# A change to a kernel

A Trainium2 kernel in Tile for eight cores. Each change is traced through the code before it is run; then its result is given, and at the end why.

## The inputs

From the reference program:

~~~python
D_MODEL = 1024
BATCH = 1
SEQ = 512
DEPTH = 1
DEC_BATCH = 1
DEC_SEQ = 256
PAST_LEN = 128
N_META = 16
N_ATT_HEADS = 8
ATT_DH = 64
ATT_DV = 2 * ATT_DH
ATT_QK = N_ATT_HEADS * 2 * ATT_DH
ATT_V = N_ATT_HEADS * ATT_DV
Q_BLOCK = 128
NUM_BUCKETS = 32
MAX_DISTANCE = 128
SSM_HEADS = 16
SSM_HEADDIM = 64
SSM_INNER = SSM_HEADS * SSM_HEADDIM
SSM_GROUPS = 2
SSM_STATE = 64
SSM_CONV = 7
SSM_CONV_DIM = SSM_INNER + 2 * SSM_GROUPS * SSM_STATE
CHUNK = 128
D_MIX = ATT_V + SSM_INNER
D_IN_PROJ = 2 * ATT_QK + ATT_V + SSM_INNER + SSM_CONV_DIM + 2 * SSM_HEADS
D_FF = 2816
EPS = 1e-6
kernel_name = "hymba_diffattn_ssd_macaron_encoder"
_first_inputs = setup_float32
_narrow_inputs = setup_float32
~~~

The reference program's inputs, by name, type and shape, before any split over the cores:

~~~text
x_prompt: bfloat16 [1, 512, 1024]
x_sample: bfloat16 [1, 256, 1024]
meta_tokens: bfloat16 [16, 1024]
ffn1_norm_w: bfloat16 [1, 1024]
ffn1_w_gate: bfloat16 [1, 1024, 2816]
ffn1_w_up: bfloat16 [1, 1024, 2816]
ffn1_w_down: bfloat16 [1, 2816, 1024]
mix_norm_w: bfloat16 [1, 1024]
w_in: bfloat16 [1, 1024, 5408]
rel_bias: bfloat16 [32, 8]
lambda_q1: bfloat16 [1, 64]
lambda_k1: bfloat16 [1, 64]
lambda_q2: bfloat16 [1, 64]
lambda_k2: bfloat16 [1, 64]
attn_subln_w: bfloat16 [1, 128]
conv_w: bfloat16 [1, 7, 1280]
conv_b: bfloat16 [1, 1280]
dt_bias_fwd: bfloat16 [1, 16]
dt_bias_bwd: bfloat16 [1, 16]
a_log_fwd: bfloat16 [1, 16]
a_log_bwd: bfloat16 [1, 16]
ssm_d: bfloat16 [1, 16]
ssm_norm_w: bfloat16 [1, 1024]
w_out: bfloat16 [1, 2048, 1024]
ffn2_norm_w: bfloat16 [1, 1024]
ffn2_w_gate: bfloat16 [1, 1024, 2816]
ffn2_w_up: bfloat16 [1, 1024, 2816]
ffn2_w_down: bfloat16 [1, 2816, 1024]
final_norm_w: bfloat16 [1024]
~~~

## The kernel

This version passes the check below.

~~~python
import numpy as np
import concourse.bass as bass
import concourse.tile as tile
from concourse import mybir
from concourse.kernels.custom_comms import mesh
BF = mybir.dt.bfloat16
F32 = mybir.dt.float32
ALU = mybir.AluOpType
ACT = mybir.ActivationFunctionType
G = [list(range(8))]
C8 = ("core_a", "core_b", "hbm")
EPS = 1e-6
KT = 8
NR = 100
NP, NO = 64, 36
FJ = (128, 128, 96)
VW = 1056
VOFF = 528
def input_shard_spec():
    s = {
        "rel_bias": (None, C8),
        "x_prompt": (None, C8, None),
    }
    for f in ("ffn1", "ffn2"):
        s[f + "_w_gate"] = (None, None, C8)
        s[f + "_w_up"] = (None, None, C8)
    for n in ("dt_bias_fwd", "dt_bias_bwd", "a_log_fwd", "a_log_bwd", "ssm_d"):
        s[n] = (None, C8)
    return s
def _bucket_onehot():
    j = np.arange(VW)
    rel = j - VOFF
    n = np.abs(rel)
    nf = np.maximum(n, 1).astype(np.float32)
    large = 8 + (np.log(nf / np.float32(8)) / np.float32(np.log(16.0)) * np.float32(8)).astype(np.int32)
    th = [8, 12, 16, 23, 32, 46, 64, 91]
    large = np.zeros_like(n)
    for i, t in enumerate(th):
        large = np.where(n >= t, 8 + i, large)
    large = np.minimum(large, 15)
    b = np.where(rel > 0, 16, 0) + np.where(n < 8, n, large)
    oh = np.zeros((32, VW), np.float32)
    oh[b, j] = 1.0
    return oh
def kernel(tc, ins, outs):
    with tc.manual_schedule(engines={mybir.EngineType.Activation}):
        _body(tc, ins, outs)
def _body(tc, ins, outs):
    import contextlib
    import ml_dtypes
    nc = tc.nc
    bf = ml_dtypes.bfloat16
    eye = np.eye(128, dtype=np.float32)
    tri = np.triu(np.ones((128, 128), np.float32))
    cst = np.concatenate([eye, tri, tri.T, eye[::-1]], 1).astype(bf)
    cst_d = nc.inline_tensor(cst, name="cst_tab")
    oh_d = nc.inline_tensor(_bucket_onehot().astype(bf), name="oh_tab")
    vrow_d = nc.dram_tensor("vrow", [1, VW], BF)
    V, S, P_, T = nc.vector, nc.scalar, nc.gpsimd, nc.tensor
    LNEXP, SILU = "natural_log_exp_and_others", "silu_and_others"
    SYNC = mybir.DependencyInfo(mybir.DependencyClass.Sync, mybir.DependencyReason.DATA)
    def after(a, b, why="pace the weight loads"):
        tc.add_manual_dep(a.ins, b.ins.name, SYNC, reason=why)
    with contextlib.ExitStack() as es:
        cp = es.enter_context(tc.sbuf_pool(name="const", bufs=1))
        wp = es.enter_context(tc.sbuf_pool(name="wts", bufs=1))
        ap = es.enter_context(tc.sbuf_pool(name="acts", bufs=1))
        tp = es.enter_context(tc.sbuf_pool(name="tmp", bufs=2))
        ps = es.enter_context(tc.psum_pool(name="ps", bufs=1))
        NB = {"big": 2, "a": 2, "b": 1, "c": 1}
        def psum(tag, shape, dt=F32):
            return ps.tile(shape, dt, tag=tag, name="p_" + tag, bufs=NB[tag])
        x0 = tp.tile([NR, 1024], BF, tag="hw", name="x0", bufs=1)
        xs, me = ins["x_sample"][0], ins["meta_tokens"]
        pid_s = nc.sync.partition_id()
        nc.scalar.dma_start(out=x0[0:NP, :], in_=ins["x_prompt"][0])
        off = nc.s_assert_within(pid_s * 36 * (pid_s > 0) - 32 * (pid_s > 0), 0, 220)
        d0 = nc.sync.dma_start(out=x0[NP:NR, :], in_=xs[bass.ds(off, 36), :], cond=pid_s > 0)
        for p0, p1, srcr in ((64, 80, me[:, :]), (80, 96, me[:, :]), (96, 100, xs[0:4, :])):
            d1 = nc.sync.dma_start(out=x0[p0:p1, :], in_=srcr, cond=pid_s == 0)
            tc.declare_no_dep(d1.ins, d0.ins, reason="the two loads run on different cores")
        cs = cp.tile([128, 512], BF, name="cs")
        nc.scalar.dma_start(out=cs[:], in_=cst_d[:, :])
        ident, triu, tril, flip = (cs[:, 128 * i : 128 * i + 128] for i in range(4))
        rA = cp.tile([41, 128], BF, name="rA")
        for i, n in enumerate(("ffn1_norm_w", "mix_norm_w", "ffn2_norm_w", "final_norm_w", "ssm_norm_w")):
            w = ins[n][:] if n == "final_norm_w" else ins[n][0]
            nc.scalar.dma_start(out=rA[8 * i : 8 * i + 8, :], in_=w.rearrange("(k p) -> k p", p=128))
        nc.scalar.dma_start(out=rA[40:41, :], in_=ins["attn_subln_w"][:, :])
        S.preload_act_table_set(LNEXP)
        ones = cp.tile([128, 128], BF, name="ones")
        V.memset(ones[:], 1.0)
        epsT = cp.tile([128, 1], F32, name="epsT")
        V.memset(epsT[:], EPS)
        wg, wu, wd = {}, {}, {}
        def load_gu(f, hold=None):
            wg[f] = wp.tile([128, KT, 352], BF, tag="wg", name="wg" + f)
            wu[f] = wp.tile([128, KT, 352], BF, tag="wu", name="wu" + f)
            r = []
            for w, n in ((wg[f], "_w_gate"), (wu[f], "_w_up")):
                for h in range(2):
                    r.append(
                        nc.sync.dma_start(
                            out=w[:, 4 * h : 4 * h + 4, :],
                            in_=ins[f + n][0].rearrange("(k p) f -> p k f", p=128)[:, 4 * h : 4 * h + 4, :],
                        )
                    )
            return r
        def load_wd(f, j):
            fj = FJ[j]
            if j == 0:
                wd[f] = []
            w = wp.tile([fj, 8, 1024], BF, tag="wd%d" % j, name="wd%d" % j)
            wd[f].append(w)
            src = ins[f + "_w_down"][0].rearrange("(r f) d -> f r d", r=8)
            return [
                nc.sync.dma_start(
                    out=w[:, 2 * q : 2 * q + 2, :], in_=src[128 * j : 128 * j + fj, 2 * q : 2 * q + 2, :]
                )
                for q in range(4)
            ]
        def chain(dmas, depth=2):
            for a, b in zip(dmas[depth:], dmas[:-depth]):
                after(a, b)
        gu1 = load_gu("ffn1")
        hT = ap.tile([128, KT, NR], F32, name="hT")
        px = psum("b", [128, KT, NR], BF)
        for k in range(KT):
            T.transpose(px[:, k, :], x0[:, 128 * k : 128 * k + 128], ident[0:NR, 0:NR])
        V.tensor_copy(hT[:], px[:])
        pr = psum("c", [128, 41], BF)
        T.transpose(pr[:], rA[:], ident[0:41, 0:41])
        cA = cp.tile([128, 41], F32, name="cA")
        V.tensor_copy(cA[:], pr[:])
        n1w, n2w, n3w, n4w, snw = (cA[:, 8 * i : 8 * i + 8] for i in range(5))
        slw08 = cp.tile([128, 1], F32, name="slw08")
        V.tensor_scalar(slw08[:], cA[:, 40:41], 1.0 - (0.8 - 0.6), None, ALU.mult)
        def rsqrt_mean(dst, src, n, eps=None):
            S.activation(dst, src, ACT.Ln, bias=epsT[:] if eps is None else eps, scale=1.0 / n)
            S.activation(dst, dst, ACT.Exp, scale=-0.5)
        marks = {}
        def rms_gather(hT, wcol):
            sq = tp.tile([128, KT, NR], BF, tag="sq", name="sq", bufs=1)
            hw_ = tp.tile([128, KT, NR], F32, tag="hw", name="hw", bufs=1)
            ss = psum("a", [128, NR])
            for h in range(2):
                sl = slice(4 * h, 4 * h + 4)
                S.activation(sq[:, sl, :], hT[:, sl, :], ACT.Square)
                V.tensor_tensor(hw_[:, sl, :], hT[:, sl, :], wcol[:, sl].unsqueeze(2).to_broadcast([128, 4, NR]), ALU.mult)
                for k in range(4 * h, 4 * h + 4):
                    T.matmul(ss[:], lhsT=ones[:], rhs=sq[:, k, :], start=k == 0, stop=k == KT - 1)
            rs = tp.tile([128, NR], F32, tag="rs", name="rs")
            rsqrt_mean(rs[:], ss[:], 1024)
            res = []
            for nm, c0, n in (("P", 0, NP), ("O", NP, NO)):
                mine = tp.tile([128, KT, n], BF, tag="mine" + nm, name="mine", bufs=1)
                m_ = V.tensor_tensor(
                    mine[:], hw_[:, :, c0 : c0 + n], rs[:, c0 : c0 + n].unsqueeze(1).to_broadcast([128, KT, n]), ALU.mult
                )
                u = ap.tile([128, KT, 8, n], BF, tag="uT" + nm, name="uT")
                mesh.tile_mesh_allgather_device(
                    tc, u[:], mine[:], "R p k c -> S p k R c", replica_groups=G, stream="ag" + nm
                )
                res.append(u)
            marks["mine"] = m_
            return res
        def uP(u, k):
            return u[0][:, k].rearrange("p r c -> p (r c)")
        def uO(u, k):
            return u[1][:, k].rearrange("p r c -> p (r c)")
        def ffn(f, u, hT, next_set, hook=None):
            hrs = []
            first = {}
            for j, fj in enumerate(FJ):
                hid = tp.tile([128, 8, NR], BF, tag="hid", name="hid")
                for uX, c0, n, tg, tu in ((uP, 0, NP, "a", "b"), (uO, NP, NO, "a", "c")):
                    pg = psum(tg, [128, 8, n])
                    pu = psum(tu, [128, 8, n])
                    for pt, w in ((pg, wg[f]), (pu, wu[f])):
                        for k in range(KT):
                            m = T.matmul(
                                pt[0:fj],
                                lhsT=w[:, k, 128 * j : 128 * j + fj],
                                rhs=uX(u, k),
                                start=k == 0,
                                stop=k == KT - 1,
                            )
                            first.setdefault((j, c0), m)
                    sg = tp.tile([128, 8, n], F32, tag="sg%d" % n, name="sg", bufs=1)
                    S.activation(sg[0:fj], pg[0:fj], ACT.Silu)
                    V.tensor_tensor(hid[0:fj, :, c0 : c0 + n], sg[0:fj], pu[0:fj], ALU.mult)
                hr = ap.tile([128, 8, NR], BF, tag="hr%d" % j, name="hr")
                mesh.tile_mesh_alltoall_device(tc, hr[0:fj], hid[0:fj], replica_groups=G, stream="a2a%d" % j)
                hrs.append(hr)
            S.preload_act_table_set(next_set)
            if hook:
                hook(first)
            acc = [psum("big", [128, 4, NR]) for i in range(2)]
            for j, fj in enumerate(FJ):
                for b in range(2):
                    for r in range(8):
                        for m in range(4 * b, 4 * b + 4):
                            T.matmul(
                                acc[b][:, m % 4, :],
                                lhsT=wd[f][j][:, r, 128 * m : 128 * m + 128],
                                rhs=hrs[j][0:fj, r, :],
                                start=(j == 0 and r == 0 and m % 4 == 0),
                                stop=(j == 2 and r == 7),
                                skip_group_check=True,
                            )
            for i in range(2):
                V.scalar_tensor_tensor(
                    hT[:, 4 * i : 4 * i + 4, :], acc[i][:], 0.5, hT[:, 4 * i : 4 * i + 4, :], ALU.mult, ALU.add
                )
        u = rms_gather(hT, n1w)
        gidx = pid_s // 4
        win = wp.tile([128, KT, 772], BF, name="win")
        wsrc = ins["w_in"][0].rearrange("(k p) f -> p k f", p=128)
        pieces = [
            (pid_s * 128 + 2048, 128, 640),
            (pid_s * 2 + 5376, 2, 768),
            (pid_s * 2 + 5392, 2, 770),
            (gidx * 64 + 5120, 64, 512),
            (gidx * 64 + 5248, 64, 576),
            (pid_s * 128 + 4096, 128, 384),
            (pid_s * 128 + 3072, 128, 256),
            (pid_s * 128 + 1024, 128, 128),
            (pid_s * 128, 128, 0),
        ]
        QC, KC, ZC, XC, BCC, VC = 0, 128, 256, 384, 512, 640
        wo = wp.tile([128, 16, 1024], BF, tag="wo", name="wo")
        wd1 = load_wd("ffn1", 0)
        after(wd1[0], marks["mine"])
        after(wd1[1], marks["mine"])
        prm = cp.tile([128, 8], BF, name="prm")
        small = []
        for i, n in enumerate(("dt_bias_fwd", "dt_bias_bwd", "a_log_fwd", "a_log_bwd")):
            small.append(nc.sync.dma_start(out=prm[:, 2 * i : 2 * i + 2], in_=ins[n][:, :].to_broadcast([128, 2])))
        dskb = cp.tile([128, 1], BF, name="dskb")
        for h in range(2):
            small.append(
                nc.sync.dma_start(out=dskb[64 * h : 64 * h + 64, :], in_=ins["ssm_d"][:, h : h + 1].to_broadcast([64, 1]))
            )
        lamb = cp.tile([128, 4, 64], BF, name="lamb")
        for i, n in enumerate(("lambda_q1", "lambda_k1", "lambda_q2", "lambda_k2")):
            small.append(nc.sync.dma_start(out=lamb[:, i, :], in_=ins[n][:, :].to_broadcast([128, 64])))
        prf = cp.tile([128, 8], F32, name="prf")
        V.tensor_copy(prf[:], prm[:])
        dsk = cp.tile([128, 1], F32, name="dsk")
        V.tensor_copy(dsk[:], dskb[:])
        Am = cp.tile([128, 4], F32, name="Am")
        S.activation(Am[:], prf[:, 4:8], ACT.Exp)
        lam = cp.tile([128, 1], F32, name="lam")
        lsum = cp.tile([128, 2], F32, name="lsum")
        lj = cp.tile([128, 64], F32, name="lj")
        for i in range(2):
            V.tensor_tensor_reduce(
                out=lj[:], in0=lamb[:, 2 * i, :], in1=lamb[:, 2 * i + 1, :], scale=1.0, scalar=0.0,
                op0=ALU.mult, op1=ALU.add, accum_out=lsum[:, i : i + 1],
            )
        lex = cp.tile([128, 2], F32, name="lex")
        S.activation(lex[:], lsum[:], ACT.Exp)
        V.tensor_tensor(lam[:], lex[:, 1:2], lex[:, 0:1], ALU.subtract)
        V.tensor_scalar(lam[:], lam[:], -(0.8 - 0.6), None, ALU.add)
        lm = cp.tile([128, 1], F32, name="lm")
        il = cp.tile([128, 2], F32, name="il")
        epl = cp.tile([128, 1], F32, name="epl")
        sth = cp.tile([128, 1], F32, name="sth")
        V.scalar_tensor_tensor(lm[:], lam[:], -1.0, lam[:], ALU.mult, ALU.max)
        V.tensor_scalar(lm[:], lm[:], 1.0, None, ALU.max)
        V.reciprocal(il[:, 0:1], lm[:])
        V.tensor_tensor(il[:, 1:2], lam[:], il[:, 0:1], ALU.mult)
        V.tensor_tensor(epl[:], il[:, 0:1], il[:, 0:1], ALU.mult)
        V.tensor_scalar(epl[:], epl[:], EPS, 1e-19, ALU.mult, ALU.max)
        V.tensor_scalar(sth[:], il[:, 0:1], 1.8446e19, None, ALU.mult)
        V.tensor_tensor(sth[:], sth[:], sth[:], ALU.mult)
        S.preload_act_table_set(SILU)
        rB = cp.tile([16, 128], BF, name="rB")
        cw_src, cb_src = ins["conv_w"][0], ins["conv_b"]
        for (o_, n, tl, c0) in ((pid_s * 128, 128, 0, 0), (gidx * 64 + 1024, 64, 1, 0), (gidx * 64 + 1152, 64, 1, 64)):
            small.append(nc.sync.dma_start(out=rB[tl : tl + 1, c0 : c0 + n], in_=cb_src[:, bass.ds(o_, n)]))
            small.append(
                nc.sync.dma_start(out=rB[2 + 7 * tl : 9 + 7 * tl, c0 : c0 + n], in_=cw_src[:, bass.ds(o_, n)])
            )
        rb = cp.tile([32, 1], BF, name="rb")
        small.append(nc.sync.dma_start(out=rb[:], in_=ins["rel_bias"][:, :]))
        oh = tp.tile([32, VW], BF, tag="lg", name="oh")
        small.append(nc.sync.dma_start(out=oh[:], in_=oh_d[:, :]))
        def prepare():
            pb = psum("c", [128, 16], BF)
            T.transpose(pb[:], rB[:], ident[0:16, 0:16])
            cB = cp.tile([128, 16], F32, name="cB")
            V.tensor_copy(cB[:], pb[:])
            diag = cp.tile([128, 14, 128], BF, name="diag")
            for t in range(14):
                V.tensor_scalar(diag[:, t, :], ident, cB[:, 2 + t : 3 + t], None, ALU.mult)
            return cB, diag
        prep = []
        def hook1(first):
            w = wd1 + load_wd("ffn1", 1) + load_wd("ffn1", 2)
            for o_, n, dst in pieces:
                w.append(nc.sync.dma_start(out=win[:, :, dst : dst + n], in_=wsrc[:, :, bass.ds(o_, n)]))
            chain(w)
            prep.extend(prepare())
        ffn("ffn1", u, hT, LNEXP, hook1)
        cB, diag = prep
        u = rms_gather(hT, n2w)
        TS = [128] * 6 + [16, 16]
        TC = [0, 128, 256, 384, 544, 672, 512, 528]
        def tok(k, i):
            c = TC[i]
            return uP(u, k)[:, c : c + 128] if i < 4 else uO(u, k)[:, c - 512 : c - 512 + TS[i]]
        vS = ap.tile([128, 8, 128], BF, name="vS")
        dtr = ap.tile([128, 8, 4], F32, name="dtr")
        V.memset(dtr[:, 6:8, :], 0.0)
        firstV = None
        for i in range(8):
            pv = psum("a", [128, 132])
            n = TS[i]
            for k in range(KT):
                m_ = T.matmul(pv[0:n, :], lhsT=tok(k, i), rhs=win[:, k, VC : VC + 132], start=k == 0, stop=k == KT - 1)
                if i == 6 and k == 0:
                    firstV = m_
            V.tensor_tensor(dtr[0:n, i, :], pv[0:n, 128:132], prf[0:n, 0:4], ALU.add)
            S.copy(vS[0:n, i, :], pv[0:n, 0:128])
        w2 = load_gu("ffn2")
        after(w2[0], firstV)
        after(w2[1], firstV)
        for q in range(8):
            w2.append(
                nc.sync.dma_start(
                    out=wo[:, 2 * q : 2 * q + 2, :],
                    in_=ins["w_out"][0].rearrange("(k p) d -> p k d", p=128)[:, 2 * q : 2 * q + 2, :],
                )
            )
        for j in range(3):
            w2 += load_wd("ffn2", j)
        chain(w2)
        qT = ap.tile([128, 800], BF, name="qT")
        kT = ap.tile([128, 800], BF, name="kT")
        zs = ap.tile([128, 800], BF, name="zs")
        CW = 534 + 278
        xraw = ap.tile([128, CW], BF, name="xraw")
        braw = ap.tile([128, CW], BF, name="braw")
        for t in (xraw, braw):
            for c0 in (0, 531, 534, 534 + 275):
                V.memset(t[:, c0 : c0 + 3], 0.0)
        def proj(col):
            p = psum("big", [128, 800])
            for k in range(KT):
                T.matmul(p[:, 0:512], lhsT=win[:, k, col : col + 128], rhs=uP(u, k), start=k == 0, stop=k == KT - 1)
            for k in range(KT):
                T.matmul(p[:, 512:800], lhsT=win[:, k, col : col + 128], rhs=uO(u, k), start=k == 0, stop=k == KT - 1)
            return p
        dt = ap.tile([128, 8, 4], F32, name="dt")
        V.memset(dt[:, 6:8, :], 0.0)
        spa = ap.tile([128, 8, 4], F32, name="spa")
        V.scalar_tensor_tensor(spa[:], dtr[:], -1.0, dtr[:], ALU.mult, ALU.max)
        S.activation(spa[:], spa[:], ACT.Exp, scale=-1.0)
        S.activation(spa[:], spa[:], ACT.Ln, bias=1.0)
        V.scalar_tensor_tensor(dt[:, 0:6, :], dtr[:, 0:6, :], 0.0, spa[:, 0:6, :], ALU.max, ALU.add)
        V.scalar_tensor_tensor(dt[0:16, 6:8, :], dtr[0:16, 6:8, :], 0.0, spa[0:16, 6:8, :], ALU.max, ALU.add)
        dtA = ap.tile([128, 8, 4], F32, name="dtA")
        V.scalar_tensor_tensor(dtA[:], dt[:], -1.0, Am[:].unsqueeze(1).to_broadcast([128, 8, 4]), ALU.mult, ALU.mult)
        dhi = ap.tile([128, 8, 4], BF, name="dhi")
        dlo = ap.tile([128, 8, 4], BF, name="dlo")
        V.tensor_copy(dhi[:], dtA[:])
        V.tensor_tensor(dlo[:], dtA[:], dhi[:], ALU.subtract)
        pa = psum("c", [128, 3, 32])
        for i, m in enumerate((triu, tril, ones[:])):
            for q, d in enumerate((dhi, dlo)):
                T.matmul(pa[:, i, :], lhsT=m, rhs=d[:].rearrange("p a b -> p (a b)"), start=q == 0, stop=q == 1)
        aS = ap.tile([128, 8, 4], F32, name="aS")
        aE = ap.tile([128, 8, 4], F32, name="aE")
        V.tensor_copy(aS[:, :, 0:2], pa[:, 0, :].rearrange("p (a b) -> p a b", b=4)[:, :, 0:2])
        V.tensor_copy(aS[:, :, 2:4], pa[:, 1, :].rearrange("p (a b) -> p a b", b=4)[:, :, 2:4])
        V.tensor_copy(aE[:], pa[:, 2, :].rearrange("p (a b) -> p a b", b=4))
        wS = ap.tile([128, 8, 4], F32, name="wS")
        V.tensor_tensor(wS[:], aE[:], aS[:], ALU.subtract)
        S.activation(wS[:], wS[:], ACT.Exp)
        V.tensor_tensor(wS[:], wS[:], dt[:], ALU.mult)
        decA = ap.tile([128, 8, 4], F32, name="decA")
        S.activation(decA[:], aE[:], ACT.Exp)
        dec = ap.tile([128, 4, 2], F32, name="dec")
        for s, (f, b) in enumerate(((0, 2), (1, 1), (2, 0), (4, 4))):
            P_.tensor_copy(dec[0:64, s, :], decA[0:64, f, 0:2])
            P_.tensor_copy(dec[64:128, s, :], decA[64:128, b, 2:4])
        D = ap.tile([128, 8, 2, 128], BF, name="D")
        ER = ap.tile([128, 8, 2, 128], BF, name="ER")
        for i in range(8):
            n = TS[i]
            row = psum("aabc"[i % 4], [128, 4, 128])
            for c in range(4):
                for q, d in enumerate((dhi, dlo)):
                    T.matmul(
                        row[:, c, 0:n],
                        lhsT=d[:, i, c : c + 1].to_broadcast([128, 128]),
                        rhs=(triu if c < 2 else tril)[:, 0:n],
                        start=q == 0,
                        stop=q == 1,
                    )
            E = tp.tile([128, 2, 128], F32, tag="E", name="E")
            bt_ = tp.tile([128, 2, 128], F32, tag="bt", name="bt")
            V.tensor_tensor(
                bt_[0:n, :, 0:n], row[0:n, 2:4, 0:n], aS[0:n, i, 2:4].unsqueeze(2).to_broadcast([n, 2, n]), ALU.subtract
            )
            for h in range(2):
                V.scalar_tensor_tensor(
                    E[0:n, h, 0:n], row[0:n, h, 0:n], aS[0:n, i, h : h + 1], bt_[0:n, h, 0:n], ALU.subtract, ALU.min
                )
            S.activation(ER[0:64, i, :, 0:n], row[0:64, 0:2, 0:n], ACT.Exp)
            S.activation(ER[64:128, i, :, 0:n], row[64:128, 2:4, 0:n], ACT.Exp)
            eE = tp.tile([128, 2, 128], BF, tag="eE", name="eE")
            S.activation(eE[0:n, :, 0:n], E[0:n, :, 0:n], ACT.Exp)
            D2 = tp.tile([128, 2, 128], BF, tag="D2", name="D2")
            for t, m, c in ((D[0:n, i], triu, 0), (D2[0:n], tril, 2)):
                P_.tensor_tensor(
                    t[:, :, 0:n],
                    m[0:n, 0:n].unsqueeze(1).to_broadcast([n, 2, n]),
                    dt[0:n, i, c : c + 2].unsqueeze(2).to_broadcast([n, 2, n]),
                    ALU.mult,
                )
            P_.tensor_tensor(D[0:n, i, :, 0:n], D[0:n, i, :, 0:n], D2[0:n, :, 0:n], ALU.add)
            V.tensor_tensor(D[0:n, i, :, 0:n], eE[0:n, :, 0:n], D[0:n, i, :, 0:n], ALU.mult)
        S.preload_act_table_set(SILU)
        for col, t in ((BCC, braw), (XC, xraw)):
            p = proj(col)
            V.tensor_copy(t[:, 19 : 19 + 512], p[:, 0:512])
            V.tensor_copy(t[:, 3:19], p[:, 512:528])
            V.tensor_copy(t[:, 537 : 537 + 272], p[:, 528:800])
        vr = tp.tile([1, VW], BF, tag="lg", name="vr")
        for q in range(3):
            pv = psum("c", [1, 352])
            T.matmul(pv[:], lhsT=rb[:], rhs=oh[:, 352 * q : 352 * q + 352], start=True, stop=True)
            V.tensor_copy(vr[:, 352 * q : 352 * q + 352], pv[:])
        nc.sync.dma_start(out=vrow_d[:, :], in_=vr[:])
        MBW = VW - 127
        mb = cp.tile([128, MBW], BF, name="mb")
        mbr = ap.tile([128, MBW], BF, tag="hpb", name="mbr")
        vflat = vrow_d[0, 0:MBW]
        nc.sync.dma_start(out=mbr[:], in_=bass.AP(tensor=vflat.tensor, offset=0, ap=[[1, 128], [1, MBW]]))
        xc = ap.tile([128, 800], BF, name="xc")
        BT = ap.tile([128, 800], BF, name="BT")
        CC = ap.tile([128, 800], BF, name="CC")
        for tl, raw in ((1, braw), (0, xraw)):
            c = psum("big", [128, 800])
            for o0, n, r0 in ((0, 512, 16), (512, 16, 0), (528, 272, 534)):
                for j in range(7):
                    T.matmul(
                        c[:, o0 : o0 + n], lhsT=diag[:, tl * 7 + j, :], rhs=raw[:, r0 + j : r0 + j + n],
                        start=j == 0, stop=j == 6,
                    )
            for dst, p0, p1 in ((xc, 0, 128),) if tl == 0 else ((CC, 64, 128), (BT, 0, 64)):
                for c0, c1 in ((0, 512), (512, 800)):
                    S.activation(dst[p0:p1, c0:c1], c[p0:p1, c0:c1], ACT.Silu, bias=cB[p0:p1, tl : tl + 1])
            if tl == 1:
                nc.sync.dma_start(out=CC[0:64, :], in_=CC[64:128, :])
        xB = ap.tile([128, 8, 192], BF, name="xB")
        for i0 in (0, 2, 4, 6):
            n = TS[i0]
            pt = psum("c", [128, 2, 192], BF)
            for e in range(2):
                c0 = TC[i0 + e]
                T.transpose(pt[0:n, e, 0:128], xc[:, c0 : c0 + n], ident)
                T.transpose(pt[0:n, e, 128:192], BT[0:64, c0 : c0 + n], ident[0:64, 0:64])
            V.tensor_copy(xB[0:n, i0 : i0 + 2, :], pt[0:n])
        hp = ap.tile([128, 6, 128], F32, name="hp")
        hpb = ap.tile([128, 8, 128], BF, tag="hpb", name="hpb")
        P_.memset(hpb[:], 0.0)
        psts = [psum("c", [128, 4, 128]), psum("b", [128, 2, 128])]
        xws = {}
        for i in (6, 3, 0, 2, 1, 7, 5, 4):
            n = TS[i]
            xws[i] = xw = tp.tile([128, 4, 64], BF, tag="xw", name="xw", bufs=4)
            P_.tensor_tensor(
                xw[0:n].rearrange("p (d h) c -> p d h c", d=2),
                xB[0:n, i, 0:128].rearrange("p (h c) -> p h c", h=2).unsqueeze(1).to_broadcast([n, 2, 2, 64]),
                wS[0:n, i, :].rearrange("p (d h) -> p d h", d=2).unsqueeze(3).to_broadcast([n, 2, 2, 64]),
                ALU.mult,
            )
        SEQ = ((0, [6, 0, 1, 2, 3], 0), (4, [7, 4, 5], 3))
        for (s0, seq, dec0), pst in zip(SEQ, psts):
            L = len(seq) - 1
            for s in range(L):
                for d, i in ((0, seq[s]), (1, seq[::-1][s])):
                    n = TS[i]
                    T.matmul(
                        pst[64 * d : 64 * d + 64, s, :],
                        lhsT=xB[0:n, i, 128:192],
                        rhs=xws[i][0:n, 2 * d : 2 * d + 2, :].rearrange("p h c -> p (h c)"),
                        start=True,
                        stop=True,
                    )
            for s in range(L):
                if s == 0:
                    V.tensor_copy(hp[:, s0, :], pst[:, 0, :])
                else:
                    for h in range(2):
                        cc = slice(64 * h, 64 * h + 64)
                        V.scalar_tensor_tensor(
                            hp[:, s0 + s, cc], hp[:, s0 + s - 1, cc], dec[:, dec0 + s - 1, h : h + 1],
                            pst[:, s, cc], ALU.mult, ALU.add,
                        )
                P_.tensor_copy(hpb[0:64, seq[s + 1], :], hp[0:64, s0 + s, :])
                P_.tensor_copy(hpb[64:128, seq[::-1][s + 1], :], hp[64:128, s0 + s, :])
        for i in (6, 7, 4, 5, 0, 1, 2, 3):
            n, c0 = TS[i], TC[i]
            g = psum("a", [128, 128])
            T.matmul(g[0:n, 0:n], lhsT=BT[0:64, c0 : c0 + n], rhs=CC[0:64, c0 : c0 + n], start=True, stop=True)
            V.tensor_tensor(
                D[0:n, i, :, 0:n], D[0:n, i, :, 0:n], g[0:n, 0:n].unsqueeze(1).to_broadcast([n, 2, n]), ALU.mult
            )
            V.tensor_tensor(
                ER[:, i, :, 0:n], ER[:, i, :, 0:n], CC[:, c0 : c0 + n].unsqueeze(1).to_broadcast([128, 2, n]), ALU.mult
            )
        for c0, w in ((0, 512), (512, MBW - 512)):
            pm = psum("c", [128, 512])
            T.matmul(pm[:, 0:w], lhsT=flip, rhs=mbr[:, c0 : c0 + w], start=True, stop=True)
            V.tensor_copy(mb[:, c0 : c0 + w], pm[:, 0:w])
        pz = proj(ZC)
        S.activation(zs[:, 0:512], pz[:, 0:512], ACT.Silu)
        S.activation(zs[:, 512:800], pz[:, 512:800], ACT.Silu)
        S.preload_act_table_set(LNEXP)
        pk = proj(KC)
        for c0, c1 in ((0, 512), (512, 800)):
            S.copy(kT[:, c0:c1], pk[:, c0:c1])
        pq_ = proj(QC)
        for c0, c1 in ((0, 512), (512, 800)):
            V.tensor_scalar(qT[:, c0:c1], pq_[:, c0:c1], 0.125, None, ALU.mult)
        mixS = ap.tile([128, 8, NR], BF, name="mixS")
        mixA = ap.tile([128, 8, NR], BF, tag="uTO", name="mixA")
        yt = tp.tile([128, 512], F32, tag="sg64", name="yt", bufs=1)
        for chunks, g0, gn, mslice in (([6, 7, 4, 5], 512, 288, slice(NP, NR)), ([0, 1, 2, 3], 0, 512, slice(0, NP))):
            py = psum("b", [128, 512])
            for i in chunks:
                n, c0 = TS[i], TC[i]
                o0 = c0 - g0
                for h in range(2):
                    cc = slice(64 * h, 64 * h + 64)
                    T.matmul(py[cc, o0 : o0 + n], lhsT=xB[0:n, i, cc], rhs=D[0:n, i, h, 0:n], start=True, stop=False)
                    T.matmul(py[cc, o0 : o0 + n], lhsT=hpb[:, i, cc], rhs=ER[:, i, h, 0:n], start=False, stop=True)
            V.scalar_tensor_tensor(
                yt[:, 0:gn], xc[:, g0 : g0 + gn], dsk[:], py[:, 0:gn], ALU.mult, ALU.add
            )
            V.tensor_tensor(
                mixS[:, :, mslice],
                yt[:, 0:gn].rearrange("p (r c) -> p r c", r=8),
                zs[:, g0 : g0 + gn].rearrange("p (r c) -> p r c", r=8),
                ALU.mult,
            )
        sR = ap.tile([128, 8, NR], BF, tag="hr0", name="sR")
        mesh.tile_mesh_alltoall_device(tc, sR[:], mixS[:], replica_groups=G, stream="a2a0")
        osb = ap.tile([128, 800], F32, tag="uTP", name="osb")
        def scores(i):
            seq = 0 if i in (0, 1, 2, 3, 6) else 1
            L = (528, 272)[seq]
            n, c0 = TS[i], TC[i]
            pos0 = {6: 0, 7: 0, 4: 16, 5: 144}.get(i, 16 + 128 * i)
            o = VOFF - 127 - pos0
            nm = tp.tile([128, 2], F32, tag="mx", name="nm")
            sm = tp.tile([128, 2], F32, tag="sme", name="sme")
            pr = []
            for t in range(2):
                d = slice(64 * t, 64 * t + 64)
                sc = psum("big", [128, 1024])
                q = qT[d, c0 : c0 + n]
                if seq == 0:
                    T.matmul(sc[0:n, 0:16], lhsT=q, rhs=kT[d, 512:528], start=True, stop=True)
                    T.matmul(sc[0:n, 16:512], lhsT=q, rhs=kT[d, 0:496], start=True, stop=True)
                    T.matmul(sc[0:n, 512:528], lhsT=q, rhs=kT[d, 496:512], start=True, stop=True)
                else:
                    T.matmul(sc[0:n, 0:272], lhsT=q, rhs=kT[d, 528:800], start=True, stop=True)
                lg = tp.tile([128, 528], F32, tag="lg", name="lg")
                V.tensor_tensor_reduce(
                    out=lg[0:n, 0:L], in0=sc[0:n, 0:L], in1=mb[0:n, o : o + L], scale=-1.0, scalar=3.0e38,
                    op0=ALU.add, op1=ALU.min, accum_out=nm[0:n, t : t + 1],
                )
                pt = tp.tile([128, 528], BF, tag="pt%d" % t, name="pt")
                S.activation(
                    pt[0:n, 0:L], lg[0:n, 0:L], ACT.Exp, bias=nm[0:n, t : t + 1], scale=-1.0, accum_out=sm[0:n, t : t + 1]
                )
                pr.append(pt)
            V.reciprocal(sm[0:n, :], sm[0:n, :])
            V.tensor_tensor(sm[0:n, :], sm[0:n, :], il[0:n, :], ALU.mult)
            a = tp.tile([128, 528], BF, tag="a", name="a")
            V.tensor_scalar(a[0:n, 0:L], pr[0][0:n, 0:L], sm[0:n, 0:1], None, ALU.mult)
            V.scalar_tensor_tensor(a[0:n, 0:L], pr[1][0:n, 0:L], sm[0:n, 1:2], a[0:n, 0:L], ALU.mult, ALU.add)
            return i, seq, a
        def turn(i, seq, a):
            L = (528, 272)[seq]
            n = TS[i]
            np_ = (L - 16) // 128
            pT = psum("bc"[order.index(i) % 2], [128, 5, 128], BF)
            for kt in range(np_):
                T.transpose(pT[:, kt, 0:n], a[0:n, 16 + 128 * kt : 144 + 128 * kt], ident[0:n, 0:n])
            T.transpose(pT[0:16, 4, 0:n], a[0:n, 0:16], ident[0:n, 0:n])
            aT = tp.tile([128, 5, 128], BF, tag="aT", name="aT")
            S.copy(aT[:, 0:np_, 0:n], pT[:, 0:np_, 0:n])
            V.tensor_copy(aT[0:16, 4, 0:n], pT[0:16, 4, 0:n])
            return i, seq, aT
        def values(i, seq, aT):
            L = (528, 272)[seq]
            n, c0 = TS[i], TC[i]
            np_ = (L - 16) // 128
            pq = psum("a", [128, 128])
            for kt in range(np_):
                T.matmul(pq[:, 0:n], lhsT=vS[:, (0, 4)[seq] + kt, :], rhs=aT[:, kt, 0:n], start=kt == 0, stop=False)
            T.matmul(pq[:, 0:n], lhsT=vS[0:16, 6 + seq, :], rhs=aT[0:16, 4, 0:n], start=False, stop=True)
            S.copy(osb[:, c0 : c0 + n], pq[:, 0:n])
        def subln(c0, n, dst):
            sqa = tp.tile([128, 288], BF, tag="sqa", name="sqa")
            S.activation(sqa[:, 0:n], osb[:, c0 : c0 + n], ACT.Square)
            pss = psum("a", [128, 288])
            T.matmul(pss[:, 0:n], lhsT=ones[:], rhs=sqa[:, 0:n], start=True, stop=True)
            rr = tp.tile([128, 288], F32, tag="rr", name="rr")
            rsqrt_mean(rr[:, 0:n], pss[:, 0:n], 128, epl[:])
            V.scalar_tensor_tensor(rr[:, 0:n], pss[:, 0:n], sth[:], rr[:, 0:n], ALU.is_lt, ALU.mult)
            r = dst.shape[1]
            V.scalar_tensor_tensor(
                dst, osb[:, c0 : c0 + n].rearrange("p (r c) -> p r c", r=r), slw08[:],
                rr[:, 0:n].rearrange("p (r c) -> p r c", r=r), ALU.mult, ALU.mult,
            )
        def ssm_sum():
            sqs = tp.tile([128, KT, NR], BF, tag="sq", name="sqs", bufs=1)
            S.activation(sqs[:], sR[:], ACT.Square)
            ss = psum("a", [128, NR])
            for k in range(KT):
                T.matmul(ss[:], lhsT=ones[:], rhs=sqs[:, k, :], start=k == 0, stop=k == KT - 1)
            ssb = tp.tile([128, NR], F32, tag="rs", name="ssb")
            V.tensor_copy(ssb[:], ss[:])
            sw = tp.tile([128, KT, NR], F32, tag="hw", name="sw", bufs=1)
            P_.tensor_tensor(sw[:], sR[:], snw.unsqueeze(2).to_broadcast([128, KT, NR]), ALU.mult)
            return ssb, sw
        def ssm_norm(ssb, sw):
            rs = tp.tile([128, NR], F32, tag="rs", name="rs")
            rsqrt_mean(rs[:], ssb[:], 1024)
            sN = ap.tile([128, 8, NR], BF, tag="hr2", name="sN")
            P_.tensor_tensor(sN[:], sw[:], rs[:].unsqueeze(1).to_broadcast([128, 8, NR]), ALU.mult)
            return sN
        order = [7, 4, 5, 6, 0, 1, 2, 3]
        fin = {6: (512, 288, mixA[:, :, NP:NR]), 1: (0, 256, mixA[:, 0:4, 0:NP]), 3: (256, 256, mixA[:, 4:8, 0:NP])}
        q = [scores(i) for i in order[:2]]
        v = []
        for i in order[2:] + [None] * 3:
            if i is not None:
                q.append(scores(i))
                if i == 0:
                    ssm = ssm_sum()
                if i == 1:
                    sN = ssm_norm(*ssm)
            if q:
                v.append(turn(*q.pop(0)))
            if len(v) > 1 or not q:
                w = v.pop(0)
                values(*w)
                if w[0] in fin:
                    subln(*fin[w[0]])
        assert not q and not v
        aR = ap.tile([128, 8, NR], BF, tag="hr1", name="aR")
        mesh.tile_mesh_alltoall_device(tc, aR[:], mixA[:], replica_groups=G, stream="a2a1")
        acc = [psum("big", [128, 4, NR]) for i in range(2)]
        for src, k0 in ((sN, 8), (aR, 0)):
            for b in range(2):
                for r in range(8):
                    for m in range(4 * b, 4 * b + 4):
                        T.matmul(
                            acc[b][:, m % 4, :],
                            lhsT=wo[:, k0 + r, 128 * m : 128 * m + 128],
                            rhs=src[:, r, :],
                            start=(k0 == 8 and r == 0 and m % 4 == 0),
                            stop=(k0 == 0 and r == 7),
                            skip_group_check=True,
                        )
        for i in range(2):
            sl = slice(4 * i, 4 * i + 4)
            V.tensor_tensor(hT[:, sl, :], acc[i][:], hT[:, sl, :], ALU.add)
        u = rms_gather(hT, n3w)
        S.preload_act_table_set(SILU)
        ffn("ffn2", u, hT, LNEXP)
        sq = tp.tile([128, KT, NR], BF, tag="sq", name="sqf", bufs=1)
        ss = psum("a", [128, NR])
        yf = tp.tile([128, KT, NR], F32, tag="hw", name="yf", bufs=1)
        for h in range(2):
            sl = slice(4 * h, 4 * h + 4)
            S.activation(sq[:, sl, :], hT[:, sl, :], ACT.Square)
            V.tensor_tensor(yf[:, sl, :], hT[:, sl, :], n4w[:, sl].unsqueeze(2).to_broadcast([128, 4, NR]), ALU.mult)
            for k in range(4 * h, 4 * h + 4):
                T.matmul(ss[:], lhsT=ones[:], rhs=sq[:, k, :], start=k == 0, stop=k == KT - 1)
        rs = tp.tile([128, NR], F32, tag="rs", name="rsf")
        rsqrt_mean(rs[:], ss[:], 1024)
        yall = wp.tile([NR, 8, 1024], BF, tag="wo", name="yall")
        for h in range(2):
            sl = slice(4 * h, 4 * h + 4)
            yb = tp.tile([128, 4, NR], BF, tag="yb", name="yb")
            V.tensor_tensor(yb[:], yf[:, sl, :], rs[:].unsqueeze(1).to_broadcast([128, 4, NR]), ALU.mult)
            po = psum(("a", "b")[h], [NR, 4, 128], BF)
            for k in range(4):
                T.transpose(po[:, k, :], yb[:, k, :], ident)
            yo = tp.tile([NR, 512], BF, tag="yo", name="yo")
            V.tensor_copy(yo[:], po[:].rearrange("p k c -> p (k c)"))
            cc = slice(512 * h, 512 * h + 512)
            mesh.tile_mesh_allgather_device(
                tc, yall[:, :, cc], yo[:], "R p f -> S p R f", replica_groups=G, stream=("agP", "agO")[h]
            )
            nc.sync.dma_start(
                out=outs[0][0].rearrange("(r p) d -> p r d", r=8)[:, :, cc], in_=yall[0:NP, :, cc]
            )
            nc.sync.dma_start(out=outs[1][0, 0:4, cc], in_=yall[96:100, 0, cc])
            nc.sync.dma_start(
                out=outs[1][0, 4:256, cc].rearrange("(r p) d -> p r d", r=7), in_=yall[NP:NR, 1:8, cc]
            )
~~~

## The check

Each version is built for the chip and then run in the instruction-level simulator with its race detector on. The run must end, and the outputs must be finite and agree with the reference within bounds. A version can fail by a data race, a semaphore race, a deadlock, NaN or inf, wrong values, a read of memory that it has not written, or a refusal by the build. The simulator fills memory that was never written with NaN and refuses most reads of bytes that still belong to an earlier tile. Tile gives a tile its slot at its first write; tiles of one tag take their slots in the order in which the code first writes them, while other ready work may be reordered; a deadlock over slots is found when the kernel is built.

## Change 1, to the kernel above

~~~diff
--- before.py
+++ after.py
@@ -59,6 +59,7 @@
     V, S, P_, T = nc.vector, nc.scalar, nc.gpsimd, nc.tensor
     LNEXP, SILU = "natural_log_exp_and_others", "silu_and_others"
     SYNC = mybir.DependencyInfo(mybir.DependencyClass.Sync, mybir.DependencyReason.DATA)
+    ORDER = mybir.DependencyInfo(mybir.DependencyClass.NoSync, mybir.DependencyReason.DATA)
     def after(a, b, why="pace the weight loads"):
         tc.add_manual_dep(a.ins, b.ins.name, SYNC, reason=why)
     with contextlib.ExitStack() as es:
@@ -248,32 +249,6 @@
         V.tensor_copy(prf[:], prm[:])
         dsk = cp.tile([128, 1], F32, name="dsk")
         V.tensor_copy(dsk[:], dskb[:])
-        Am = cp.tile([128, 4], F32, name="Am")
-        S.activation(Am[:], prf[:, 4:8], ACT.Exp)
-        lam = cp.tile([128, 1], F32, name="lam")
-        lsum = cp.tile([128, 2], F32, name="lsum")
-        lj = cp.tile([128, 64], F32, name="lj")
-        for i in range(2):
-            V.tensor_tensor_reduce(
-                out=lj[:], in0=lamb[:, 2 * i, :], in1=lamb[:, 2 * i + 1, :], scale=1.0, scalar=0.0,
-                op0=ALU.mult, op1=ALU.add, accum_out=lsum[:, i : i + 1],
-            )
-        lex = cp.tile([128, 2], F32, name="lex")
-        S.activation(lex[:], lsum[:], ACT.Exp)
-        V.tensor_tensor(lam[:], lex[:, 1:2], lex[:, 0:1], ALU.subtract)
-        V.tensor_scalar(lam[:], lam[:], -(0.8 - 0.6), None, ALU.add)
-        lm = cp.tile([128, 1], F32, name="lm")
-        il = cp.tile([128, 2], F32, name="il")
-        epl = cp.tile([128, 1], F32, name="epl")
-        sth = cp.tile([128, 1], F32, name="sth")
-        V.scalar_tensor_tensor(lm[:], lam[:], -1.0, lam[:], ALU.mult, ALU.max)
-        V.tensor_scalar(lm[:], lm[:], 1.0, None, ALU.max)
-        V.reciprocal(il[:, 0:1], lm[:])
-        V.tensor_tensor(il[:, 1:2], lam[:], il[:, 0:1], ALU.mult)
-        V.tensor_tensor(epl[:], il[:, 0:1], il[:, 0:1], ALU.mult)
-        V.tensor_scalar(epl[:], epl[:], EPS, 1e-19, ALU.mult, ALU.max)
-        V.tensor_scalar(sth[:], il[:, 0:1], 1.8446e19, None, ALU.mult)
-        V.tensor_tensor(sth[:], sth[:], sth[:], ALU.mult)
         S.preload_act_table_set(SILU)
         rB = cp.tile([16, 128], BF, name="rB")
         cw_src, cb_src = ins["conv_w"][0], ins["conv_b"]
@@ -286,6 +261,34 @@
         small.append(nc.sync.dma_start(out=rb[:], in_=ins["rel_bias"][:, :]))
         oh = tp.tile([32, VW], BF, tag="lg", name="oh")
         small.append(nc.sync.dma_start(out=oh[:], in_=oh_d[:, :]))
+        def scalars():
+            Am = cp.tile([128, 4], F32, name="Am")
+            S.activation(Am[:], prf[:, 4:8], ACT.Exp)
+            lam = cp.tile([128, 1], F32, name="lam")
+            lsum = cp.tile([128, 2], F32, name="lsum")
+            lj = cp.tile([128, 64], F32, name="lj")
+            for i in range(2):
+                V.tensor_tensor_reduce(
+                    out=lj[:], in0=lamb[:, 2 * i, :], in1=lamb[:, 2 * i + 1, :], scale=1.0, scalar=0.0,
+                    op0=ALU.mult, op1=ALU.add, accum_out=lsum[:, i : i + 1],
+                )
+            lex = cp.tile([128, 2], F32, name="lex")
+            S.activation(lex[:], lsum[:], ACT.Exp)
+            V.tensor_tensor(lam[:], lex[:, 1:2], lex[:, 0:1], ALU.subtract)
+            V.tensor_scalar(lam[:], lam[:], -(0.8 - 0.6), None, ALU.add)
+            lm = cp.tile([128, 1], F32, name="lm")
+            il = cp.tile([128, 2], F32, name="il")
+            epl = cp.tile([128, 1], F32, name="epl")
+            sth = cp.tile([128, 1], F32, name="sth")
+            V.scalar_tensor_tensor(lm[:], lam[:], -1.0, lam[:], ALU.mult, ALU.max)
+            V.tensor_scalar(lm[:], lm[:], 1.0, None, ALU.max)
+            V.reciprocal(il[:, 0:1], lm[:])
+            V.tensor_tensor(il[:, 1:2], lam[:], il[:, 0:1], ALU.mult)
+            V.tensor_tensor(epl[:], il[:, 0:1], il[:, 0:1], ALU.mult)
+            V.tensor_scalar(epl[:], epl[:], EPS, 1e-19, ALU.mult, ALU.max)
+            V.tensor_scalar(sth[:], il[:, 0:1], 1.8446e19, None, ALU.mult)
+            V.tensor_tensor(sth[:], sth[:], sth[:], ALU.mult)
+            return Am, il, epl, sth
         def prepare():
             pb = psum("c", [128, 16], BF)
             T.transpose(pb[:], rB[:], ident[0:16, 0:16])
@@ -294,7 +297,18 @@
             diag = cp.tile([128, 14, 128], BF, name="diag")
             for t in range(14):
                 V.tensor_scalar(diag[:, t, :], ident, cB[:, 2 + t : 3 + t], None, ALU.mult)
-            return cB, diag
+            vr = tp.tile([1, VW], BF, tag="lg", name="vr")
+            for q in range(3):
+                pv = psum("bca"[q], [1, 352])
+                T.matmul(pv[:], lhsT=rb[:], rhs=oh[:, 352 * q : 352 * q + 352], start=True, stop=True)
+                V.tensor_copy(vr[:, 352 * q : 352 * q + 352], pv[:])
+            nc.sync.dma_start(out=vrow_d[:, :], in_=vr[:])
+            MBW = VW - 127
+            mb = cp.tile([128, MBW], BF, name="mb")
+            mbr = tp.tile([128, MBW], BF, tag="lg", name="mbr")
+            vflat = vrow_d[0, 0:MBW]
+            nc.sync.dma_start(out=mbr[:], in_=bass.AP(tensor=vflat.tensor, offset=0, ap=[[1, 128], [1, MBW]]))
+            return cB, diag, mb, mbr, MBW
         prep = []
         def hook1(first):
             w = wd1 + load_wd("ffn1", 1) + load_wd("ffn1", 2)
@@ -302,8 +316,9 @@
                 w.append(nc.sync.dma_start(out=win[:, :, dst : dst + n], in_=wsrc[:, :, bass.ds(o_, n)]))
             chain(w)
             prep.extend(prepare())
+            prep.extend(scalars())
         ffn("ffn1", u, hT, LNEXP, hook1)
-        cB, diag = prep
+        cB, diag, mb, mbr, MBW, Am, il, epl, sth = prep
         u = rms_gather(hT, n2w)
         TS = [128] * 6 + [16, 16]
         TC = [0, 128, 256, 384, 544, 672, 512, 528]
@@ -381,13 +396,19 @@
         V.tensor_tensor(wS[:], wS[:], dt[:], ALU.mult)
         decA = ap.tile([128, 8, 4], F32, name="decA")
         S.activation(decA[:], aE[:], ACT.Exp)
-        dec = ap.tile([128, 4, 2], F32, name="dec")
-        for s, (f, b) in enumerate(((0, 2), (1, 1), (2, 0), (4, 4))):
-            P_.tensor_copy(dec[0:64, s, :], decA[0:64, f, 0:2])
-            P_.tensor_copy(dec[64:128, s, :], decA[64:128, b, 2:4])
         D = ap.tile([128, 8, 2, 128], BF, name="D")
         ER = ap.tile([128, 8, 2, 128], BF, name="ER")
+        eE = ap.tile([128, 8, 2, 128], BF, name="eE")
+        def raw_proj(col, t):
+            p = proj(col)
+            V.tensor_copy(t[:, 19 : 19 + 512], p[:, 0:512])
+            V.tensor_copy(t[:, 3:19], p[:, 512:528])
+            V.tensor_copy(t[:, 537 : 537 + 272], p[:, 528:800])
         for i in range(8):
+            if i == 1:
+                raw_proj(BCC, braw)
+            if i == 3:
+                raw_proj(XC, xraw)
             n = TS[i]
             row = psum("aabc"[i % 4], [128, 4, 128])
             for c in range(4):
@@ -410,8 +431,7 @@
                 )
             S.activation(ER[0:64, i, :, 0:n], row[0:64, 0:2, 0:n], ACT.Exp)
             S.activation(ER[64:128, i, :, 0:n], row[64:128, 2:4, 0:n], ACT.Exp)
-            eE = tp.tile([128, 2, 128], BF, tag="eE", name="eE")
-            S.activation(eE[0:n, :, 0:n], E[0:n, :, 0:n], ACT.Exp)
+            S.activation(eE[0:n, i, :, 0:n], E[0:n, :, 0:n], ACT.Exp)
             D2 = tp.tile([128, 2, 128], BF, tag="D2", name="D2")
             for t, m, c in ((D[0:n, i], triu, 0), (D2[0:n], tril, 2)):
                 P_.tensor_tensor(
@@ -421,24 +441,15 @@
                     ALU.mult,
                 )
             P_.tensor_tensor(D[0:n, i, :, 0:n], D[0:n, i, :, 0:n], D2[0:n, :, 0:n], ALU.add)
-            V.tensor_tensor(D[0:n, i, :, 0:n], eE[0:n, :, 0:n], D[0:n, i, :, 0:n], ALU.mult)
         S.preload_act_table_set(SILU)
-        for col, t in ((BCC, braw), (XC, xraw)):
-            p = proj(col)
-            V.tensor_copy(t[:, 19 : 19 + 512], p[:, 0:512])
-            V.tensor_copy(t[:, 3:19], p[:, 512:528])
-            V.tensor_copy(t[:, 537 : 537 + 272], p[:, 528:800])
-        vr = tp.tile([1, VW], BF, tag="lg", name="vr")
-        for q in range(3):
-            pv = psum("c", [1, 352])
-            T.matmul(pv[:], lhsT=rb[:], rhs=oh[:, 352 * q : 352 * q + 352], start=True, stop=True)
-            V.tensor_copy(vr[:, 352 * q : 352 * q + 352], pv[:])
-        nc.sync.dma_start(out=vrow_d[:, :], in_=vr[:])
-        MBW = VW - 127
-        mb = cp.tile([128, MBW], BF, name="mb")
-        mbr = ap.tile([128, MBW], BF, tag="hpb", name="mbr")
-        vflat = vrow_d[0, 0:MBW]
-        nc.sync.dma_start(out=mbr[:], in_=bass.AP(tensor=vflat.tensor, offset=0, ap=[[1, 128], [1, MBW]]))
+        for c0, w in ((0, 512), (512, MBW - 512)):
+            pm = psum("c", [128, 512])
+            T.matmul(pm[:, 0:w], lhsT=flip, rhs=mbr[:, c0 : c0 + w], start=True, stop=True)
+            V.tensor_copy(mb[:, c0 : c0 + w], pm[:, 0:w])
+        dec = ap.tile([128, 4, 2], F32, name="dec")
+        for s, (f, b) in enumerate(((0, 2), (1, 1), (2, 0), (4, 4))):
+            P_.tensor_copy(dec[0:64, s, :], decA[0:64, f, 0:2])
+            P_.tensor_copy(dec[64:128, s, :], decA[64:128, b, 2:4])
         xc = ap.tile([128, 800], BF, name="xc")
         BT = ap.tile([128, 800], BF, name="BT")
         CC = ap.tile([128, 800], BF, name="CC")
@@ -451,10 +462,10 @@
                         start=j == 0, stop=j == 6,
                     )
             for dst, p0, p1 in ((xc, 0, 128),) if tl == 0 else ((CC, 64, 128), (BT, 0, 64)):
+                if dst is BT:
+                    nc.scalar.dma_start(out=CC[0:64, :], in_=CC[64:128, :])
                 for c0, c1 in ((0, 512), (512, 800)):
                     S.activation(dst[p0:p1, c0:c1], c[p0:p1, c0:c1], ACT.Silu, bias=cB[p0:p1, tl : tl + 1])
-            if tl == 1:
-                nc.sync.dma_start(out=CC[0:64, :], in_=CC[64:128, :])
         xB = ap.tile([128, 8, 192], BF, name="xB")
         for i0 in (0, 2, 4, 6):
             n = TS[i0]
@@ -465,7 +476,7 @@
                 T.transpose(pt[0:n, e, 128:192], BT[0:64, c0 : c0 + n], ident[0:64, 0:64])
             V.tensor_copy(xB[0:n, i0 : i0 + 2, :], pt[0:n])
         hp = ap.tile([128, 6, 128], F32, name="hp")
-        hpb = ap.tile([128, 8, 128], BF, tag="hpb", name="hpb")
+        hpb = ap.tile([128, 8, 128], BF, name="hpb")
         P_.memset(hpb[:], 0.0)
         psts = [psum("c", [128, 4, 128]), psum("b", [128, 2, 128])]
         xws = {}
@@ -505,6 +516,7 @@
                 P_.tensor_copy(hpb[64:128, seq[::-1][s + 1], :], hp[64:128, s0 + s, :])
         for i in (6, 7, 4, 5, 0, 1, 2, 3):
             n, c0 = TS[i], TC[i]
+            V.tensor_tensor(D[0:n, i, :, 0:n], eE[0:n, i, :, 0:n], D[0:n, i, :, 0:n], ALU.mult)
             g = psum("a", [128, 128])
             T.matmul(g[0:n, 0:n], lhsT=BT[0:64, c0 : c0 + n], rhs=CC[0:64, c0 : c0 + n], start=True, stop=True)
             V.tensor_tensor(
@@ -513,10 +525,6 @@
             V.tensor_tensor(
                 ER[:, i, :, 0:n], ER[:, i, :, 0:n], CC[:, c0 : c0 + n].unsqueeze(1).to_broadcast([128, 2, n]), ALU.mult
             )
-        for c0, w in ((0, 512), (512, MBW - 512)):
-            pm = psum("c", [128, 512])
-            T.matmul(pm[:, 0:w], lhsT=flip, rhs=mbr[:, c0 : c0 + w], start=True, stop=True)
-            V.tensor_copy(mb[:, c0 : c0 + w], pm[:, 0:w])
         pz = proj(ZC)
         S.activation(zs[:, 0:512], pz[:, 0:512], ACT.Silu)
         S.activation(zs[:, 512:800], pz[:, 512:800], ACT.Silu)
@@ -605,8 +613,9 @@
             pq = psum("a", [128, 128])
             for kt in range(np_):
                 T.matmul(pq[:, 0:n], lhsT=vS[:, (0, 4)[seq] + kt, :], rhs=aT[:, kt, 0:n], start=kt == 0, stop=False)
-            T.matmul(pq[:, 0:n], lhsT=vS[0:16, 6 + seq, :], rhs=aT[0:16, 4, 0:n], start=False, stop=True)
+            m = T.matmul(pq[:, 0:n], lhsT=vS[0:16, 6 + seq, :], rhs=aT[0:16, 4, 0:n], start=False, stop=True)
             S.copy(osb[:, c0 : c0 + n], pq[:, 0:n])
+            return m
         def subln(c0, n, dst):
             sqa = tp.tile([128, 288], BF, tag="sqa", name="sqa")
             S.activation(sqa[:, 0:n], osb[:, c0 : c0 + n], ACT.Square)
@@ -652,9 +661,9 @@
                 v.append(turn(*q.pop(0)))
             if len(v) > 1 or not q:
                 w = v.pop(0)
-                values(*w)
-                if w[0] in fin:
-                    subln(*fin[w[0]])
+                last = values(*w)
+                for f in {6: (6,), 2: (1,), 3: (3,)}.get(w[0], ()):
+                    subln(*fin[f])
         assert not q and not v
         aR = ap.tile([128, 8, NR], BF, tag="hr1", name="aR")
         mesh.tile_mesh_alltoall_device(tc, aR[:], mixA[:], replica_groups=G, stream="a2a1")
@@ -663,7 +672,7 @@
             for b in range(2):
                 for r in range(8):
                     for m in range(4 * b, 4 * b + 4):
-                        T.matmul(
+                        m_ = T.matmul(
                             acc[b][:, m % 4, :],
                             lhsT=wo[:, k0 + r, 128 * m : 128 * m + 128],
                             rhs=src[:, r, :],
@@ -671,6 +680,8 @@
                             stop=(k0 == 0 and r == 7),
                             skip_group_check=True,
                         )
+                        if k0 == 8 and r == 0 and m % 4 == 0:
+                            tc.add_manual_dep(m_.ins, last.ins.name, ORDER, reason="behind the last values")
         for i in range(2):
             sl = slice(4 * i, 4 * i + 4)
             V.tensor_tensor(hT[:, sl, :], acc[i][:], hT[:, sl, :], ALU.add)
~~~

### Trace

1. The hunks, in order.
   - `ORDER`: a NoSync dependency constant.
   - The lambda/`Am` block leaves the body and becomes `scalars()`; tiles in `cp`.
   - `prepare()` gains `vr`, three `pv` tiles on tags b, c, a, the `vrow_d` store and the `mbr` load; `mbr` moves from `ap` tag `hpb` to `tp` tag `lg`.
   - `hook1` and the unpacking of `prep`: nine names.
   - `dec` moves later; `eE` becomes `ap.tile([128, 8, 2, 128], BF)`; `raw_proj` runs at i==1 and i==3 on tag big.
   - The per-chunk `eE` tile goes; its multiply into `D` goes to the later chunk loop.
   - The flip matmuls move to just behind the SILU preload, tag c.
   - The `CC` copy goes to the scalar queue.
   - `hpb` gets its own tag.
   - `values` returns `m`; `subln` for columns 0:256 runs after chunk 2.
   - NoSync edges hold the first `sN` matmuls behind `last`.

2. Names. `prepare()` returns five values and `scalars()` four (`Am, il, epl, sth`). The unpack `cB, diag, mb, mbr, MBW, Am, il, epl, sth` takes nine in that order. `lam`, `lsum`, `lex`, `lm`, `lj` have no later reader outside. `Am` is read first by `dtA`, after ffn1. The count closes.

3. Activation tables. Does `scalars()` run Exp under SILU? In `ffn`, `S.preload_act_table_set(next_set)` with LNEXP precedes `hook(first)`, and the Activation engine is scheduled in program order. The Exp inputs come from `prf` and `lamb`, whose loads were issued before ffn1. The retained SILU preload still precedes the ffn1 Silu calls. Closed by the order preload, then hook.

4. PSUM in `prepare()`. `pb` takes c, then `pv` takes b, c, a, each 352 × 4 = 1408 B, within one 2048 B bank. The c tile of q=1 waits for the copy of `pb`; b and a wait for the ffn1 readers of `pu` and `pg`. None of those readers needs `vr`. The banks remain big 2×2, a 2, b 1, c 1, which is 8. No cycle.

5. Tag `lg`, two slots. First writes: `oh` slot 0, `vr` slot 1, `mbr` slot 0 after the third matmul on `oh`, then the first `lg` of `scores` takes slot 1 after the `vrow_d` store, the second takes slot 0 after the flip matmuls. `mbr` is 929 × 2 = 1858 B, inside the 2112 B slot. The `vrow_d` store waits for `vr`, and the `mbr` load reads `vrow_d` with the unchanged access pattern, elements 0 to 127+928 = 1055, in bounds of 1056. Tile tracks the write before the read. No cycle: `oh`'s and `rb`'s loads are written ahead of the hook.

6. `raw_proj`. The zero columns of `braw` and `xraw` (0:3, 531:537, 809:812) are memset earlier, and the copies write 3:19, 19:531, 537:809. All 812 columns are written before the convolution. `proj` uses 3200 B, two banks, with the split at column 512 on the bank edge. At i=1 and i=3 the tag big has two slots and its readers are the Vector copies just behind. Closes.

7. `eE` and `D`. `eE[0:n, i]` is written for each i under LNEXP, before the SILU preload. `V.tensor_tensor(D..., eE..., D...)` now precedes the product with `g` for the same i, rows 0:n, columns 0:n (n = 16 for i = 6, 7). The Pool sum into `D` comes earlier with a tracked dependency. All three operands are in SBUF, start at partition 0 and are BF. The product is the same three factors. Closes on values.

8. Flip matmuls and `dec`. `flip` and `mbr` are ready; `pm` on c follows rows i=3 and i=7. `mb` widths 512 and 417 cover 929. `dec` is written before the recurrence reads it.

9. `CC` copy. The loop for tl=1 visits `CC`, then `BT`; the DMA is written when `dst is BT`, after both `CC` activations. Tile adds the wait for those writes on the Activation queue; that wait is only on earlier instructions there, so the DMA cannot hold itself up by it. `xc` never matches. Readers of `CC[0:64]` come later. Closes.

10. `subln`. Values run 7, 4, 5, 6, 0, 1, 2, 3. After 6, columns 512:800 are complete; after 2, `fin[1]` needs chunks 0 and 1, done; after 3, `fin[3]` needs 2 and 3, done. All of `mixA` is written.

11. ORDER edges. Could a held first matmul (m%4 == 0, start) be overtaken by m=1 into the same bank, whose bits the start then clears? Tile gives two TensorE instructions on one tensor's bank queue order, so m=1 stays behind. `last` is chunk 3's final value matmul and needs nothing from `acc`. No cycle.

12. Space. Is there room for `eE`? The change adds 8 × 2 × 128 × 2 = 4096 B and removes the two-slot 512 B tag, 1024 B: net +3072. The `hpb` slot was max(1858, 2048) = 2048 and remains 2048; `mbr` in `lg` adds nothing. All four SBUF pools are open to the end, so their sizes add up, each tile rounded to 32 B.
   - `cp`: cs 1024, rA 256, ones 256, cA 192, lamb 512, lj 256, rB 256, cB 64, diag 3584, mb 1888, fifteen small ones at 32 = 480: 8768.
   - `wp`: wg and wu 11264, wd0..2 49152, win 12352, wo 32768: 105536.
   - `ap`: hT 3200, uTP 8192, uTO 4608, hr0..2 4800, vS 2048, dtr 128, qT/kT/zs 4800, xraw/braw 3264, the small dt group with dec 1056, D and ER 8192, xc/BT/CC 4800, xB 3072, hp 3072, hpb 2048, mixS 1600, eE 4096: 58976.
   - `tp`: hw 3200, sq 1600, rs 832, mineP 1024, mineO 576, hid 3200, sg64 2048, sg36 1152, lg 4224, E 2048, bt 2048, D2 1024, xw 2048, mx and sme 128, pt0 and pt1 4224, a 2112, aT 2560, sqa 1152, rr 2304, yb 1600, yo 2048: 41152.
   The sum is 214432 B.

13. The limit. The Trainium skill's page on SBUF gives 224 KiB active per partition less 16 KiB for DMA descriptor scratch, about 208 KiB: 229376 − 16384 = 212992 B. Before the change the same sum is 211360, which fits with 1632 B to spare. After it, 214432 exceeds the limit by 1440 B. Dropping the 32 B rounding recovers roughly 500 B, not enough. Giving `mbr` its own 1888 B would also have overflowed the earlier version, which agrees with its sharing of the `hpb` slot.

14. Weighing. The data flow, table order, slot order and edges all close. The only fault found is the space total, met at build time on every schedule. What remains uncertain is whether the usable limit is exactly 212992, since the page says about 208 KiB. The forecast is a refusal of the build for lack of SBUF, caused by the eight-chunk `eE` tile.

Verdict before the run: the build refuses it (chance of passing: 27 in 100).

### Result

The version was refused by the build.

~~~text
ValueError: Not enough space for pool "tmp" with 40.1875 kb per partition, max_allocated=0 in MemoryType.SB. There was 38.625 kb per partition left
Pool allocated at kernel.py:85
~~~

## Trying a fix

Steps 12 and 13 found it: `eE` in `ap` leaves pool "tmp" needing 40.1875 kb, the trace's 41152 B, with 38.625 kb left, 1600 B short. `xraw` and `braw` die before `qT` and `kT` are written, so sharing their slots frees 3200 B.

~~~diff
--- before.py
+++ after.py
@@ -352,10 +352,8 @@
             w2 += load_wd("ffn2", j)
         chain(w2)
-        qT = ap.tile([128, 800], BF, name="qT")
-        kT = ap.tile([128, 800], BF, name="kT")
         zs = ap.tile([128, 800], BF, name="zs")
         CW = 534 + 278
-        xraw = ap.tile([128, CW], BF, name="xraw")
-        braw = ap.tile([128, CW], BF, name="braw")
+        xraw = ap.tile([128, CW], BF, tag="xq", name="xraw")
+        braw = ap.tile([128, CW], BF, tag="bk", name="braw")
         for t in (xraw, braw):
             for c0 in (0, 531, 534, 534 + 275):
@@ -530,4 +528,6 @@
         S.activation(zs[:, 512:800], pz[:, 512:800], ACT.Silu)
         S.preload_act_table_set(LNEXP)
+        qT = ap.tile([128, 800], BF, tag="xq", name="qT")
+        kT = ap.tile([128, 800], BF, tag="bk", name="kT")
         pk = proj(KC)
         for c0, c1 in ((0, 512), (512, 800)):
~~~

Each shared slot keeps 1632 B and drops a 1600 B tile, so 3200 B come free against 1600 B missing. The last readers of `xraw` and `braw` are the convolution matmuls, written before `proj(KC)` and needing neither `kT` nor `qT`, so the new waits close no cycle. The main risk is a fault in the moved blocks that the space refusal hid; the trace's steps on slots and order make that less likely. Chance of passing: 86 in 100.

The patched version passed the check.

The run confirms that the build now finds room and that the patched version passes in the simulator; it was not run on a chip. The patch cures the fault for the check: 1600 B now stay spare. It makes the writes of `qT` and `kT` wait until the convolution has read `xraw` and `braw`. By the sums, `mixS` on tag `hr1` would be another place, freeing exactly 1600 B; that was not run. The two shared tags were not tested apart.

## Why change 1 failed

The rule, that a pool must fit in what the other open pools leave, comes from the message. The small per-chunk `eE` protected the passing kernel: by the message's figures its "tmp" took 42176 B of 43648 B. The margin of 1472 B is less than the 3072 B that the change adds on balance.

On a chip. The build refuses this version, so no program exists and nothing reaches a chip.

The trace in hindsight. The forecast of a refusal was right, and steps 12 and 13 decided it.

Step 13 is off in two numbers. "exceeds the limit by 1440 B": the message gives 41152 − 39552 = 1600 B. "which fits with 1632 B to spare": by the same message it was 1472 B.

Both differ by 160 B, because the sums of the other pools, 173280 B, plus 39552 B make 212832 B, not 212992 B. What takes the 160 B is not printed.

The doubt of step 14 about the exact limit is settled against the kernel. The refused build shows nothing of the steps on slots, tables and edges; the patched version, which keeps those lines of the change, passed.

To carry over. When a rotating temporary becomes one tile for all iterations, add the net growth per partition over every open pool before looking at ordering; here 4096 B gained against 1024 B released exceeded the remaining margin.
